# A change to a kernel

A Trainium2 kernel in raw Bass. Each change is traced through the code before it is run; then its result is given, and at the end why.

## The inputs

From the reference program:

~~~python
D_MODEL = 1024
BATCH = 1
SEQ = 256
DEPTH = 1
M_HEADS = 4
M_HEAD_DIM = D_MODEL // (2 * M_HEADS)
M_CHUNK = 64
CONV_W = 4
A_HEADS = 8
A_KV_GROUPS = 2
A_HPG = A_HEADS // A_KV_GROUPS
A_HEAD_DIM = D_MODEL // (2 * A_HEADS)
CMP_BLOCK = 32
CMP_STRIDE = 16
SEL_BLOCK = 64
SEL_TOP_N = 16
WINDOW = 512
Q_BLOCK = 128
FORCED_BONUS = 1e3
NUM_BUCKETS = 32
MAX_DISTANCE = 128
N_EXPERTS = 32
TOP_K = 4
D_EXPERT = D_MODEL
SWIGLU_LIMIT = 7.0
SWIGLU_ALPHA = 1.702
EXPERT_ROWS = 128
EPS = 1e-6
D_MIX = M_HEADS * M_HEAD_DIM + A_HEADS * A_HEAD_DIM
SPLIT_SIZES = (
    M_HEADS * M_HEAD_DIM,
    M_HEADS * M_HEAD_DIM,
    M_HEADS * M_HEAD_DIM,
    M_HEADS * M_HEAD_DIM,
    M_HEADS,
    M_HEADS,
    A_HEADS * A_HEAD_DIM,
    A_KV_GROUPS * A_HEAD_DIM,
    A_KV_GROUPS * A_HEAD_DIM,
    A_KV_GROUPS * A_HEAD_DIM,
    A_KV_GROUPS * A_HEAD_DIM,
    A_KV_GROUPS * A_HEAD_DIM,
    A_KV_GROUPS * A_HEAD_DIM,
    A_HEADS * 3,
)
D_IN = sum(SPLIT_SIZES)
DEPTH_2 = 2
def setup_inputs(seed=0):
    out = dict(first_inputs(seed))
    for name, value in second_inputs(seed + 1).items():
        if name != "x":
            out[name + "_2"] = value
    return out
def setup_inputs(seed=0):
    import zlib
    import numpy as np
    out = dict(_drawn_inputs(seed))
    spreads = {}
    factors = {'g_post_ffn': 3.16,
     'pos_cmp_k': 8.0,
     'b_router': 3.717,
     'b_up': 8.0,
     'b_down': 8.0,
     'q_norm_g_2': 8.0,
     'k_norm_g_2': 7.055,
     'lambda_q1_2': 3.279,
     'subln_g_2': 4.251,
     'b_rg_2': 8.0,
     'b_ig_2': 8.0,
     'rec_norm_g_2': 3.858,
     'norm_ffn_g_2': 3.72}
    for name, (base, spread) in spreads.items():
        noise = np.random.default_rng([zlib.crc32(name.encode()), seed]).standard_normal(out[name].shape)
        drawn = base * np.exp(spread * noise) if base else spread * noise
        out[name] = __import__('jax').numpy.asarray(drawn.astype(out[name].dtype))
    for name, factor in factors.items():
        out[name] = (out[name] * factor).astype(out[name].dtype)
    return out
~~~

## The kernel

This version passes the check below. Parts that the changes do not touch are left out, as marked.

~~~python
import math
from contextlib import ExitStack
import numpy as np
import concourse.bass as bass
from concourse import mybir
F32 = mybir.dt.float32
I32 = mybir.dt.int32
ALU = mybir.AluOpType
ACT = mybir.ActivationFunctionType
AX_X = mybir.AxisListType.X
P = 128
D = 1024
CHUNKS = D // P
S = 256
# ... lines 15 to 20 left out
AH, AG, AD = 8, 2, 64
CMP_BLOCK, CMP_STRIDE = 32, 16
NCMP = (S - CMP_BLOCK) // CMP_STRIDE + 1
# ... lines 24 to 41 left out
SLOTS, SLOT = 13, 2048
EARLY_SLOTS = 8
# ... lines 44 to 56 left out
    half = BUCKETS // 2
# ... lines 58 to 108 left out
def spread(ap, n):
    return ap.unsqueeze(1).broadcast_to([ap.shape[0], n, ap.shape[1]])
# ... lines 111 to 134 left out
def filled_before(slot):
    return sum(1 for n in range(N_EARLY) if n % EARLY_SLOTS == slot)
# ... lines 137 to 146 left out
placed listed list_turned table_ready biases_in gates_turned gates_t steps_v steps_a ada_used cmp_w_in rows_copied c_in c_turned params2_in params2_turned lam_in lam_exp lam_made lru_log""".split()
# ... lines 148 to 168 left out
def build(nc, x, c, w_ada, b_ada, g_pre_mix, g_post_mix, g_pre_ffn, g_post_ffn, w_in, b_gates, conv_qk,
# ... lines 170 to 177 left out
    pos_at = n1 + n2
    n_cols = pos_at + 64
    trel = nc.dram_tensor("bias_by_distance", (AH, 384), F32)
    with ExitStack() as ctx:
        def sb(name, shape, dt=F32, stack=ctx):
            return stack.enter_context(nc.sbuf_tensor(name, shape, dt))
        s = {n: ctx.enter_context(nc.semaphore(n)) for n in SEMS}
        slot_in = [ctx.enter_context(nc.semaphore(f"slot_in{i}")) for i in range(SLOTS)]
        pb = [ctx.enter_context(nc.psum_tensor(f"bank{i}", [P, 512], F32)) for i in range(8)]
        ring = sb("ring", [P, SLOTS, SLOT])
        cst = sb("cst", [P, cwidth])
        C = {n: cst[:, a:a + w] for n, (a, w) in cat.items()}
        PC = sb("param_cols", [P, n_cols])
        xT = sb("xT", [P, CHUNKS, T2])
        ones = sb("ones", [P, P])
        eps = sb("eps", [P, 1])
        mean_d = sb("mean_d", [P, P])
        hT = sb("hT", [P, CHUNKS, T2])
        sq = sb("sq", [P, CHUNKS, T2])
        yT = sb("yT", [P, CHUNKS, T2])
        rstd = sb("rstd", [P, T2])
        mod = sb("modulation", [P, 48])
        gt1 = sb("gt1", [P, CHUNKS])
        gt2 = sb("gt2", [P, CHUNKS])
        A2 = sb("A2", [P, CHUNKS])
        wr = sb("w_router_sb", [P, CHUNKS, E])
        brr = sb("b_router_sb", [1, E])
        lam = sb("lam", [P, L2])
        LQ = sb("lambda_q", [4, HD2])
        LK = sb("lambda_k", [4, HD2])
        lam_sum = sb("lambda_sum", [4, 2])
        lru_c = sb("lru_decay", [P, 3, 8])
        gains = sb("gains", [P, 2, L2])
        xv = xT[:, :, META:T2]
        hv, sqv, yv = hT[:, :, 0:S], sq[:, :, 0:S], yT[:, :, 0:S]
        one = ExitStack()
        b1 = lambda name, shape, dt=F32: sb(name, shape, dt, one)
        PR1 = b1("param_rows1", [n1, P])
        PR2 = b1("param_rows2", [n2, P])
        POSR = b1("pos_rows", [64, P])
        xin = yT[:].rearrange("p k n -> p (k n)")[:, 0:TT * D].rearrange("p (t d) -> p t d", t=TT)
        rbx = b1("rel_bias_sb", [BUCKETS + 1, AH])
        BG = b1("gate_bias", [MH, 2])
        wg = b1("w_gate_rows", [P, CHUNKS, 8])
        wga = b1("w_branch_gates", [P, CHUNKS, 24])
        spare = ring[:, EARLY_SLOTS:SLOTS, :].rearrange("p a n -> p (a n)")
        spare_at = [0]
        def in_spare(n):
            a = spare_at[0]
# ... lines 227 to 238 stand in the diff
        CR = b1("c_rows", [CHUNKS, P])
        sc = b1("silu_c", [P, CHUNKS])
        share = b1("share", [P, 1])
        A1 = b1("A1", [P, CHUNKS])
        GR = b1("gate_rows", [MH, 2, S])
        GW = b1("gate_work", [MH, 6, S])
        MM = b1("max_rows", [MH, 2, S])
        aC = b1("a_cols", [P, 2 * MH])
        GA = b1("branch_gates", [P, TT, 24])
        CV = b1("conv_out", [P, 8, S])
        GB = CV
        QT = b1("q_nsa", [P, 4, S])
        KD = b1("k_nsa", [P, 4, S])
        VS = b1("v_nsa", [P, 2, TT, P])
        VM = b1("v_mlstm", [P, TT, 512])
        metain = VM[0:META, :, :].rearrange("p t n -> p (t n)")
        SO = b1("sig_o", [P, 4, S])
        KC = b1("k_cmp", [P, 2, NCMP])
        VC = b1("v_cmp", [NCMP, 2, AD])
        idle_h = hT[:].rearrange("p k n -> p (k n)")
        idle_s = sq[:].rearrange("p k n -> p (k n)")
        two_of = lambda flat, a, n: flat[:, a:a + 2 * n].rearrange("p (b n) -> p b n", b=2)
        DE = b1("decay", [P, 2, 384])
        WT = two_of(idle_h, 0, 384)
        PT = idle_h[:, 0:4 * 384].rearrange("p (b n) -> p b n", b=4)
        EN = two_of(idle_s, 0, S)
        DD = two_of(idle_s, 512, S)
        PR01 = idle_s[:, 0:4 * 384].rearrange("p (b n) -> p b n", b=4)
        prob_rows = lambda pair, side: DE[:, side, :] if pair % 3 == 2 else PR01[:, 2 * (pair % 3) + side, :]
        CL = idle_s[:, 1792:1792 + 16 * NCMP].rearrange("p (a i) -> p a i", a=16)
        CM = idle_h[:, 1536:1600].rearrange("p (a i) -> p a i", a=4)
        TR = idle_h[0:AH, 0:384]
        PTC = CV[0:NCMP, :, :]
        NM = b1("neg_max", [P, 16, 2])
        SM = b1("prob_sum", [P, 16, 2])
        one.close()
        two = ExitStack()
        b2 = lambda name, shape, dt=F32: sb(name, shape, dt, two)
        E1 = 32 * BLOCKS + 1
# ... lines 278 to 318 left out
        def sync_block1(sp):
# ... lines 320 to 328 left out
            for name, src in rows.items():
                a = r1[name]
                sp.dma_start(PR1[a:a + ROWS1[name], :], src).then_inc(s["params_in"], 16)
            for a, src in ((0, pos_cmp_k), (CMP_BLOCK, pos_cmp_v)):
                for half in (0, AD):
                    sp.dma_start(POSR[a:a + CMP_BLOCK, half:half + AD], src[0]).then_inc(s["params_in"], 16)
            sp.dma_start(rbx[0:BUCKETS, :], rel_bias).then_inc(s["bias_rows_in"], 16)
            for n, (kind, j) in enumerate(EARLY):
                if n == 1:
                    sp.dma_start(cst[:, at_ident + P:cwidth], consts[:, at_ident + P:cwidth]).then_inc(s["consts_in"], 16)
                if n >= EARLY_SLOTS:
                    sp.wait_ge(*early_used(n - EARLY_SLOTS))
                sp.dma_start(slab(n % EARLY_SLOTS, CHUNKS, 256), slab_src(kind, j)).then_inc(slot_in[n % EARLY_SLOTS], 16)
        def scalar_loads(act):
# ... lines 343 to 350 left out
            for name, src in rows.items():
                a = r2[name] - n1
                act.dma_start(PR2[a:a + ROWS2[name], :], src).then_inc(s["params2_in"], 16)
            for name, src in (("q_norm_g_2", q_norm_g_2), ("k_norm_g_2", k_norm_g_2)):
                a = r2[name] - n1
                act.dma_start(PR2[a:a + L2, :].rearrange("l (two d) -> l two d", two=2), spread(src, 2)).then_inc(s["params2_in"], 16)
            act.dma_start(wr[:], w_router[0].rearrange("(k p) n -> p k n", p=P)).then_inc(s["small_in"], 16)
            act.dma_start(brr[:], b_router).then_inc(s["small_in"], 16)
            for i, (dst, src) in enumerate(((LQ, lambda_q1_2), (LK, lambda_k1_2), (LQ, lambda_q2_2), (LK, lambda_k2_2))):
                act.dma_start(dst[2 * (i // 2):2 * (i // 2) + 2, :], src).then_inc(s["small_in"], 16)
        def gpsimd_block1(pool):
            pool.memset(rbx[BUCKETS:BUCKETS + 1, :], NEG).then_inc(s["const_ready"], 1)
            pool.wait_ge(s["const_ready"], 1)
            pool.memset(ones[:], 1.0).then_inc(s["const_ready"], 1)
            pool.memset(mean_d[:], 1.0 / D).then_inc(s["const_ready"], 1)
            pool.memset(ZC[:, :, 0:3], 0.0).then_inc(s["const_ready"], 1)
            pool.memset(eps[:], EPS).then_inc(s["const_ready"], 1)
            pool.memset(share[:], 1.0 / 32).then_inc(s["const_ready"], 1)
            pool.wait_ge(s["const_ready"], 6)
            pool.wait_ge(s["consts_in"], 16)
            for h in range(MH):
                pool.wait_ge(s["decay_ready"], h + 1)
                blocks = DE[:, h % 2, 0:384].rearrange("p (b j) -> p b j", b=3)[:, 0:3:2, :]
                pool.tensor_tensor(blocks, blocks, spread(C["causal"], 2), ALU.mult).then_inc(s["decay_masked"], 1)
        def scalar_block1(act):
            st = Steps(act, s["steps_a"])
            def root(summed, bank, done):
                act.wait_ge(s[summed], 1)
                act.activation(rstd[:, 0:S], bank[:, 0:S], ACT.Sqrt, bias=eps[:]).then_inc(s[done], 1)
            act.wait_ge(s["c_turned"], 1)
            act.activation(sc[:], pb[4][:, 448:448 + CHUNKS], ACT.Sigmoid).then_inc(s["c_sig"], 1)
            act.wait_ge(s["x_turned"], 1)
            act.wait_ge(s["const_ready"], 5)
            for t in range(TT):
                for half in range(2):
                    act.activation(xT[:, 4 * half:4 * half + 4, META + P * t:META + P * t + P],
                                   pb[2 * t + half][:].rearrange("p (k n) -> p k n", k=4), ACT.Copy)
            act.activation(xT[:, :, 0:META], pb[5][:, 0:CHUNKS * META].rearrange("p (k n) -> p k n", k=CHUNKS), ACT.Copy)\
               .then_inc(s["residual_ready"], 1)
            root("norm_summed", pb[5], "var_ready")
            act.wait_ge(s["trel_made"], 1)
            act.activation(TR, pb[5][0:AH, 0:384], ACT.Copy).then_inc(s["trel_copied"], 1)
            act.wait_ge(s["trel_copied"], 1)
            act.dma_start(trel.ap(), TR).then_inc(s["trel_out"], 16)
            act.wait_ge(s["trel_out"], 16)
# ... lines 396 to 403 stand in the diff
            ins.then_inc(s["bias_ready"], 1)
            def z_wait(u):
                act.wait_ge(s["z_made"], u + 1)
            def pair(u):
                return pb[u % 4][:].rearrange("p (k n) -> p k n", k=2)
            act.wait_ge(s["small_in"], 16 * N_SMALL)
            z_wait(0)
            act.activation(GR[:, 0, :], pb[0][0:MH, 0:S], ACT.Identity, bias=BG[:, 0:1])
            act.activation(GR[:, 1, :], pb[0][0:MH, S:2 * S], ACT.Identity, bias=BG[:, 1:2]).then_inc(s["z_out"], 1)
            z_wait(1)
            act.activation(GA[:], pb[1][:, 0:48].rearrange("p (t n) -> p t n", t=2), ACT.Sigmoid).then_inc(s["z_out"], 1)
            def conv_sigmoid(j):
                act.wait_ge(s["conv_ready"], j + 1)
                if j >= 2:
                    act.wait_ge(s["qk_ready"], j - 1)
                act.activation(SG[:, j % 2, :, :], CV[:, 2 * j:2 * j + 2, :], ACT.Sigmoid).then_inc(s["conv_sig"], 1)
            for j in range(4):
                z_wait(2 + j)
                if j == 0:
                    act.wait_ge(s["const_ready"], 4)
                act.activation(ZC[:, 2 * j:2 * j + 2, 3:3 + S], pair(2 + j), ACT.Copy).then_inc(s["z_out"], 1)
            z_wait(6)
            act.activation(KCV[:], pair(6), ACT.Copy).then_inc(s["z_out"], 1)
            conv_sigmoid(0)
            z_wait(7)
            act.activation(QT[:, 0:2, :], pair(7), ACT.Copy, scale=AD ** -0.5).then_inc(s["z_out"], 1)
            z_wait(8)
            act.activation(QT[:, 2:4, :], pair(8), ACT.Copy, scale=AD ** -0.5).then_inc(s["z_out"], 1)
            conv_sigmoid(1)
            for br in range(2):
                z_wait(9 + br)
                bank = pb[(9 + br) % 4]
                for g in range(AG):
                    for half in range(2):
                        act.activation(KD[AD * half:AD * half + AD, 2 * br + g, :], bank[AD * g:AD * g + AD, 0:S], ACT.Copy)
                act.activation(VS[:, br, :, :], bank[:, S:2 * S].rearrange("p (t n) -> p t n", t=2), ACT.Copy)\
# ... lines 440 to 449 stand in the diff
                act.activation(VM[:, :, 256 * j:256 * j + 256], pair(11 + j), ACT.Copy).then_inc(s["z_out"], 1)
            conv_sigmoid(3)
            for j in range(2):
                z_wait(13 + j)
                act.activation(SO[:, 2 * j:2 * j + 2, :], pair(13 + j), ACT.Sigmoid).then_inc(s["z_out"], 1)
            act.wait_ge(s["gate_abs"], 1)
            st(act.activation(GW[:, 1, :], GW[:, 0, :], ACT.Exp))
            act.activation(GW[:, 2, :], GW[:, 1, :], ACT.Ln, bias=ones[0:MH, 0:1]).then_inc(s["gate_log"], 1)
            for h in range(MH):
                act.wait_ge(s["decay_in"], h + 1)
                act.activation(DE[:, h % 2, :], DE[:, h % 2, :], ACT.Exp, scale=-1.0).then_inc(s["decay_ready"], 1)
                act.activation(EN[:, h % 2, :], pb[h][:, S:2 * S], ACT.Exp, scale=-1.0).then_inc(s["floor_ready"], 1)
            act.wait_ge(s["cmp_logit"], 1)
            act.activation(CL[:], CL[:], ACT.Exp).then_inc(s["cmp_exp"], 1)
            act.wait_ge(s["cmp_turned"], 1)
            for b in range(4):
                ins = act.activation(PTC[:, 2 * b:2 * b + 2, :], pb[b][0:NCMP, :].rearrange("p (h n) -> p h n", h=2), ACT.Copy)
            ins.then_inc(s["cmp_pt"], 1)
            def pair_exp(p):
                act.wait_ge(s["max_ready"], p + 1)
                for side in range(2):
                    u, rows = 2 * p + side, prob_rows(p, side)
                    act.activation(rows[:, 0:P], rows[:, 0:P], ACT.Exp, bias=NM[:, u, 0:1], scale=-1.0, accum_out=SM[:, u, 0:1])
                    ins = act.activation(rows[:, P:384], rows[:, P:384], ACT.Exp, bias=NM[:, u, 1:2], scale=-1.0, accum_out=SM[:, u, 1:2])
                ins.then_inc(s["prob_ready"], 1)
            def pair_copy(p):
                act.wait_ge(s["p_turned"], p + 1)
                if p >= 2:
                    act.wait_ge(s["pv_made"], p - 1)
                for side in range(2):
                    ins = act.activation(PT[:, 2 * (p % 2) + side, :], pb[2 + side][:, 0:384], ACT.Copy)
                ins.then_inc(s["pt_ready"], 1)
                if p % 2 == 1 and p > 1:
                    heads_out(p // 2 - 1)
            def heads_out(c):
                act.wait_ge(s["pv_made"], 2 * c + 2)
                act.activation(yv[:, 4 + c, :], pb[4 + c % 2][:, 0:S], ACT.Copy).then_inc(s["ya_ready"], 1)
            for p in range(PAIRS + 1):
                if p < PAIRS:
                    pair_exp(p)
# ... lines 490 to 496 left out
            for j in range(4):
                act.wait_ge(s["y_made"], j + 1)
                act.activation(hv[:, 2 * j:2 * j + 2, :], pb[j][:].rearrange("p (k n) -> p k n", k=2), ACT.Copy).then_inc(s["y_out"], 1)
            root("y_summed", pb[4], "y_var")
            root("n2_summed", pb[5], "n2_var")
            for b in range(4):
                act.wait_ge(s["h2_turned"], b + 1)
                act.activation(h2[:, b // 2, 512 * (b % 2):512 * (b % 2) + 512], pb[b][:], ACT.Copy).then_inc(s["h2_rows"], 1)
# ... lines 505 to 511 left out
            act.activation(gtT[:], pb[5][0:E, 0:S], ACT.Copy).then_inc(s["gates_t"], 1)
        def vector_block1(dve):
            st = Steps(dve, s["steps_v"])
            tt, ts, stt = dve.tensor_tensor, dve.tensor_scalar, dve.scalar_tensor_tensor
            pc = lambda name, n: PC[:, r1[name]:r1[name] + n]
            def modulation_rows(p):
                dve.wait_ge(s["ada_used"], 2 * p + 2)
                dve.tensor_copy(MR[:, p % 2, :], pb[mod_bank(p)][:]).then_inc(s["rows_copied"], 1)
# ... lines 520 to 526 left out
            dve.wait_ge(s["params_turned"], 1)
            dve.tensor_copy(PC[:, 0:n1], pb[4][:, 0:n1])
            dve.tensor_copy(PC[:, pos_at:n_cols], pb[4][:, n1:n1 + 64]).then_inc(s["params_ready"], 1)
            modulation_rows(1)
            dve.wait_ge(s["rstd_ready"], 1)
            st(tt(sqv, xv, spread(rstd[:, 0:S], CHUNKS), ALU.mult))
            dve.wait_ge(s["cmp_bias_made"], 1)
            dve.tensor_copy(CB[:], pb[0][:, 0:240]).then_inc(s["cmp_bias_ready"], 1)
            modulation_rows(2)
            modulation_rows(3)
            dve.wait_ge(s["params_ready"], 1)
            dve.wait_ge(s["trel_out"], 16)
            dve.wait_ge(s["ada_made"], 1)
            st(tt(mod[:, 0:16], pb[4][:, MOD_AT:MOD_AT + 16], PC[:, 0:16], ALU.add))
            st(stt(A1[:], mod[:, 8:16], 1.0, pc("g_pre_mix", CHUNKS), ALU.add, ALU.mult))
            for k in range(CHUNKS):
                ts(hv[:, k, :], sqv[:, k, :], A1[:, k:k + 1], mod[:, k:k + 1], ALU.mult, ALU.add).then_inc(s["h_ready"], 1)
            def conv(j):
                dve.wait_ge(s["z_out"], 3 + j)
                cw = lambda w, ch: PC[:, r1["conv_qk"] + 8 * w + ch:r1["conv_qk"] + 8 * w + ch + 1]
                for w in (3, 2, 1, 0):
                    for ch in (2 * j, 2 * j + 1):
                        src = ZC[:, ch, w:w + S]
                        if w == 3:
                            ins = ts(CV[:, ch, :], src, cw(w, ch), None, ALU.mult)
                        else:
                            ins = stt(CV[:, ch, :], src, cw(w, ch), CV[:, ch, :], ALU.mult, ALU.add)
                    if w:
                        st(ins)
                ins.then_inc(s["conv_ready"], 1)
            def silu(j):
                dve.wait_ge(s["conv_sig"], j + 1)
                dve.wait_ge(s["conv_ready"], j + 1)
                tt(CV[:, 2 * j:2 * j + 2, :], CV[:, 2 * j:2 * j + 2, :], SG[:, j % 2, :, :], ALU.mult).then_inc(s["qk_ready"], 1)
            conv(0)
            conv(1)
            modulation_rows(4)
            conv(2)
            conv(3)
            modulation_rows(5)
# ... lines 567 to 576 stand in the diff
            silu(1)
            modulation_rows(7)
            silu(2)
            modulation_rows(8)
            f, ig = GR[:, 1, :], GR[:, 0, :]
            st(stt(GW[:, 0, :], f, -1.0, f, ALU.mult, ALU.min))
            dve.sem_inc(s["gate_abs"], 1)
            modulation_rows(9)
            silu(3)
            modulation_rows(10)
            modulation_rows(11)
            dve.wait_ge(s["gate_log"], 1)
            st(stt(GW[:, 3, :], f, 0.0, GW[:, 2, :], ALU.min, ALU.subtract))
            row1 = ones[0:MH, 0:1].broadcast_to([MH, S])
            st(dve.tensor_tensor_scan(GW[:, 4, :], row1, GW[:, 3, :], 0.0, ALU.mult, ALU.add))
            st(tt(GW[:, 5, :], ig, GW[:, 4, :], ALU.subtract))
            st(dve.tensor_tensor_scan(MM[:, 0, :], row1, GW[:, 5, :], -3.0e38, ALU.mult, ALU.max))
            tt(MM[:, 1, :], MM[:, 0, :], GW[:, 4, :], ALU.add).then_inc(s["rows_ready"], 1)
            dve.wait_ge(s["a_turned"], 1)
            dve.tensor_copy(aC[:], pb[6][:, 0:2 * MH]).then_inc(s["a_ready"], 1)
            dve.wait_ge(s["a_ready"], 1)
            dve.wait_ge(s["ada_rest_made"], 1)
            st(tt(mod[:, 16:48], pb[4][:, MOD_AT + 16:MOD_AT + 48], PC[:, 16:48], ALU.add))
            dve.wait_ge(s["params2_turned"], 1)
            dve.tensor_copy(PC[:, n1:pos_at], pb[5][:, 0:n2])
            tt(gt1[:], mod[:, 16:24], pc("g_post_mix", CHUNKS), ALU.mult)
            tt(gt2[:], mod[:, 40:48], pc("g_post_ffn", CHUNKS), ALU.mult)
            stt(A2[:], mod[:, 32:40], 1.0, pc("g_pre_ffn", CHUNKS), ALU.add, ALU.mult).then_inc(s["mod_ready"], 1)
            def decay(h):
                dve.wait_ge(s["rows_spread"], h + 1)
                if h >= 2:
                    dve.wait_ge(s["w_ready"], h - 1)
                ts(DE[:, h % 2, 0:S], pb[h][:, 0:S], aC[:, h:h + 1], 0.0, ALU.subtract, ALU.max)
                ts(DE[:, h % 2, S:384], pb[h][:, P:S], aC[:, MH + h:MH + h + 1], 0.0, ALU.subtract, ALU.max)\
                    .then_inc(s["decay_in"], 1)
            def weights(h):
                dve.wait_ge(s["qk_made"], h + 1)
                dve.wait_ge(s["decay_masked"], h + 1)
                if h >= 2:
# ... lines 616 to 638 left out
            for par in range(2):
                ins = tt(CL[:, 8 * par:8 * par + 8, :], pb[par][:, 0:120].rearrange("p (a i) -> p a i", i=NCMP),
                         CB[:, 120 * par:120 * par + 120].rearrange("p (a i) -> p a i", i=NCMP), ALU.add)
# ... lines 642 to 644 left out
            tt(CL[:], CL[:], spread_last(CM[:, 0, :], NCMP), ALU.subtract).then_inc(s["cmp_logit"], 1)
# ... lines 646 to 654 left out
            tt(CL[:], CL[:], spread_last(CM[:, 3, :], NCMP), ALU.mult).then_inc(s["cmp_prob"], 1)
# ... lines 656 to 693 left out
            st(tt(sqv, hv, spread(rstd[:, 0:S], CHUNKS), ALU.mult))
# ... lines 695 to 701 left out
            st(tt(sqv, xv, spread(rstd[:, 0:S], CHUNKS), ALU.mult))
# ... lines 703 to 732 left out
            lru = PC[:, r2["lru_L_2"]:r2["lru_L_2"] + 8]
# ... lines 734 to 736 left out
            ts(gains[:, 0, :], PC[:, r2["q_norm_g_2"]:r2["q_norm_g_2"] + L2], HD2 ** -0.5, None, ALU.mult)
            for l in range(L2):
                a = r2["subln_g_2"] + l
                ts(gains[:, 1, l:l + 1], PC[:, a:a + 1], 1.0 - LAM_INIT[l], None, ALU.mult)
# ... lines 741 to 772 left out
        def tensor_block1(pe):
            mm, tp = pe.matmul, pe.transpose
            ident = C["ident"]
            def arrive(n):
                pe.wait_ge(slot_in[n % EARLY_SLOTS], 16 * (n // EARLY_SLOTS + 1))
                return slab(n % EARLY_SLOTS, CHUNKS, 256)
            def modulation(p):
# ... lines 780 to 784 left out
                for j in (2 * p, 2 * p + 1):
                    w = arrive(EARLY_AT["ada", j])
                    for k in range(CHUNKS):
                        g = 32 * (k % 4)
                        ins = mm(bank[g:g + 32, 256 * (j % 2):256 * (j % 2) + 256], sc[:, k:k + 1].broadcast_to([P, 32]), w[:, k, :],
                                 start=(k < 4), stop=(k >= 4), skip_group_check=True)
# ... lines 791 to 823 left out
            for t in range(TT):
                for i in range(NCMP):
                    a = P * t - CMP_STRIDE * i + 224
                    dst = pb[0][:, 0:240].rearrange("p (par q hh i) -> p par q hh i", par=2, q=2, hh=4)[:, :, t, :, i]
                    ins = mm(dst, C["fwd"][0:nb, a:a + P], by_par, start=True, stop=True)
# ... lines 829 to 844 left out
                return pb[u % 4]
            def columns(dst, w, first=False):
                for k in range(CHUNKS):
                    if first:
                        pe.wait_ge(s["h_ready"], k + 1)
                    ins = mm(dst, w(k), hv[:, k, :], start=(k == 0), stop=(k == CHUNKS - 1))
                return ins
            def rows(dst, w, t):
                for k in range(CHUNKS):
                    ins = mm(dst, hv[:, k, P * t:P * t + P], w(k), start=(k == 0), stop=(k == CHUNKS - 1))
                return ins
            pe.wait_ge(s["bias_ready"], 1)
            pe.wait_ge(s["small_in"], 16 * N_SMALL)
            columns(unit(0)[0:MH, 0:S], lambda k: wg[:, k, 0:4], first=True)
            columns(pb[0][0:MH, S:2 * S], lambda k: wg[:, k, 4:8]).then_inc(s["z_made"], 1)
            for t in range(TT):
                ins = rows(unit(1)[:, 24 * t:24 * t + 24], lambda k: wga[:, k, :], t)
            ins.then_inc(s["z_made"], 1)
            def column_unit(u, j):
                w = arrive(EARLY_AT["w_in", j])
                bank = unit(u)
                for m in range(2):
                    ins = columns(bank[:, S * m:S * m + S], lambda k: w[:, k, P * m:P * m + P])
                ins.then_inc(s["z_made"], 1)
            def next_pair(j):
                if j in PAIR_AFTER:
                    p = 4 + PAIR_AFTER.index(j)
                    if p > 4:
                        modulation_columns(p - 1)
                    modulation(p)
            for j in range(7):
                column_unit(2 + j, j)
                next_pair(j)
            for br in range(2):
                w = arrive(EARLY_AT["w_in", 7 + br])
                bank = unit(9 + br)
                columns(bank[:, 0:S], lambda k: w[:, k, 0:P])
                for t in range(TT):
                    ins = rows(bank[:, S + P * t:S + P * t + P], lambda k: w[:, k, P:2 * P], t)
# ... lines 884 to 899 stand in the diff
                bank = unit(11 + j)
                for t in range(TT):
                    ins = rows(bank[:, S * t:S * t + S], lambda k: w[:, k, :], t)
                ins.then_inc(s["z_made"], 1)
                next_pair(9 + j)
            for j in range(2):
                column_unit(13 + j, 11 + j)
                next_pair(11 + j)
            modulation_columns(10)
            modulation(11)
            pe.wait_ge(s["params2_in"], 16 * N_PARAM2)
            pe.wait_ge(s["cmp_out"], 1)
            tp(pb[5][:, 0:n2], PR2[:], ident[0:n2, 0:n2]).then_inc(s["params2_turned"], 1)
            modulation_columns(11).then_inc(s["ada_rest_made"], 1)
            pe.wait_ge(s["rows_ready"], 1)
            pe.wait_ge(s["params_ready"], 1)
            for t in range(TT):
                ins = tp(pb[6][:, MH * t:MH * t + MH], GW[:, 5, P * t:P * t + P], ident[0:MH, 0:MH])
            ins.then_inc(s["a_turned"], 1)
            pe.wait_ge(s["z_out"], 15)
            for h in range(MH):
                mm(pb[h][:], C["pick"][0:MH, P * h:P * h + P], MM[:].rearrange("h a n -> h (a n)"), start=True, stop=True)\
                    .then_inc(s["rows_spread"], 1)
            pe.wait_ge(s["qk_ready"], 4)
            pe.wait_ge(s["a_ready"], 1)
            def qk(h):
                if h >= 2:
                    pe.wait_ge(s["w_ready"], h - 1)
                bank = pb[4 + h % 2]
                mm(bank[:, 0:S], CV[:, 4 + h, 0:P], CV[:, h, :], start=True, stop=True)
                mm(bank[:, S:384], CV[:, 4 + h, P:S], CV[:, h, P:S], start=True, stop=True).then_inc(s["qk_made"], 1)
            def numden(h):
                pe.wait_ge(s["w_ready"], h + 1)
                if h >= 2:
                    pe.wait_ge(s["ym_ready"], h - 1)
                bank, w = pb[6 + h % 2], WT[:, h % 2, :]
                mm(bank[:, 0:S], VM[:, 0, P * h:P * h + P], w[:, 0:S], start=True, stop=False)
                mm(bank[:, P:S], VM[:, 1, P * h:P * h + P], w[:, S:384], start=False, stop=True)
                mm(bank[:, S:2 * S], ones[:], w[:, 0:S], start=True, stop=False)
                mm(bank[:, S + P:2 * S], ones[:], w[:, S:384], start=False, stop=True).then_inc(s["num_made"], 1)
# ... lines 940 to 948 left out
            half = lambda h: slice(AD * (h % 2), AD * (h % 2) + AD)
            for h in range(AH):
                for t in range(TT):
                    a = NCMP * (4 * t + h // 2)
                    ins = mm(pb[h % 2][:, a:a + NCMP], QT[half(h), h // 2, P * t:P * t + P], KC[half(h), h // 4, :], start=True, stop=True)
            ins.then_inc(s["cmp_scored"], 1)
            pe.wait_ge(s["cmp_prob"], 1)
            for h in range(AH):
                for t in range(TT):
                    ins = tp(pb[h // 2][0:NCMP, S * (h % 2) + P * t:S * (h % 2) + P * t + P], CL[:, 8 * (h % 2) + 4 * t + h // 2, :], ident)
            ins.then_inc(s["cmp_turned"], 1)
            def scores(p):
# ... lines 961 to 963 left out
                for q, keys in ((slice(0, P), slice(0, P)), (slice(P, S), slice(0, S))):
                    for side, h in enumerate(heads_of(p)):
                        dst = score_bank(p, side)[:, 0:P] if q.start == 0 else score_bank(p, side)[:, P:384]
                        ins = mm(dst, QT[half(h), h // 2, q], KD[half(h), 2 * br + h // 4, keys], start=True, stop=True)
# ... lines 968 to 976 left out
            def values(p):
# ... lines 978 to 981 left out
                v = slice(AD * (c // 2), AD * (c // 2) + AD)
# ... lines 983 to 988 left out
                if br:
                    for side, h in enumerate(heads_of(p)):
                        ins = mm(out[side][:, 0:S], VC[:, h // 4, :], PTC[:, h, :], start=False, stop=True)
# ... lines 992 to 1003 left out
            def y_mean(j):
                pe.wait_ge(s["sq_y_ready"], j + 1)
                for k in (2 * j, 2 * j + 1):
                    ins = mm(pb[4][:, 0:S], mean_d[:], sqv[:, k, :], start=(k == 0), stop=(k == CHUNKS - 1), skip_group_check=True)
# ... lines 1008 to 1060 left out
        def sync_experts(sp):
            for j in FIRST:
                if j < EARLY_SLOTS:
                    sp.wait_ge(*early_used(max(n for n in range(N_EARLY) if n % EARLY_SLOTS == j)))
                elif j == EARLY_SLOTS:
                    sp.wait_ge(s["qk_ready"], 4)
                    sp.wait_ge(s["cmp_out"], 1)
                dst, src = expert_slab(0, j)
                sp.dma_start(dst, src).then_inc(slot_in[j], 16)
            with sp.Fori(1, E) as e:
                for j in range(EXPERT_SLABS):
                    sp.wait_ge(s["slab_used"], EXPERT_SLABS * (e - 1) + j + 1)
                    dst, src = expert_slab(e, j)
                    sp.dma_start(dst, src).then_inc(slot_in[j], 16)
            sp.wait_ge(s["table_ready"], 1)
            n = sp.value_load(table[0:1, 2, 0:1], min_val=0, max_val=ITEMS)
            with sp.If(n > 0):
                e = sp.value_load(table[0:1, 1, 0:1], min_val=0, max_val=E - 1)
                for j in range(EXPERT_SLABS):
                    sp.wait_ge(s["slab_used"], EXPERT_SLABS * (E - 1) + j + 1)
                    dst, src = expert_slab(e, j)
                    sp.dma_start(dst, src).then_inc(extra_in, 16)
                with sp.Fori(1, n) as m:
                    e = sp.value_load(table[0:1, 1, bass.ds(m, 1)], min_val=0, max_val=E - 1)
                    for j in range(EXPERT_SLABS):
                        sp.wait_ge(used2[0], EXPERT_SLABS * (m - 1) + j + 1)
                        dst, src = expert_slab(e, j)
                        sp.dma_start(dst, src).then_inc(extra_in, 16)
                sp.wait_ge(q2["acc_done"], 1)
        def tensor_pass(pe, q, used, count, arrived):
# ... lines 1091 to 1098 left out
            def scatter(i, done):
                pe.wait_ge(q["y_rows"], i + 1)
                pe.wait_ge(q["pg_rows"], i + 1)
                for k in range(4):
                    for half in range(2):
                        bank = pb[4 + 2 * half + k // 2]
                        r = slice(CAP * half, CAP * half + CAP)
                        ins = mm(bank[:, S * (k % 2):S * (k % 2) + S], ye[r, P * k:P * k + P], pgt[r, :],
                                 start=False, stop=False, skip_group_check=True)
# ... lines 1108 to 1148 left out
        def tensor_experts(pe):
# ... lines 1150 to 1153 left out
            for k in range(CHUNKS):
                pe.matmul(pb[4 + k // 2][:, S * (k % 2):S * (k % 2) + S], bdn[:, P * k:P * k + P], gtT[:],
                          start=(k % 2 == 0), stop=False, skip_group_check=True)
# ... lines 1157 to 1161 left out
        def scalar_pass(act, q, used, count):
            used_sem, used_base = used
            act.wait_ge(q["gathered"], 1)
            act.activation(xe[:], bankG[:].rearrange("p (k n) -> p k n", k=CHUNKS), ACT.Copy).then_inc(q["x_rows"], 1)
            with act.Fori(0, count) as i:
# ... lines 1167 to 1169 left out
                act.activation(xe[:], bankG[:].rearrange("p (k n) -> p k n", k=CHUNKS), ACT.Copy).then_inc(q["x_rows"], 1)
                act.wait_ge(q["pg_turned"], i + 2)
                act.wait_ge(q["scattered"], i + 1)
                act.activation(pgt[:], bankG[:, 0:S], ACT.Copy).then_inc(q["pg_rows"], 1)
                act.wait_ge(used_sem, used_base + EXPERT_SLABS * i + EXPERT_SLABS)
                act.activation(ye[:], bankY[:], ACT.Copy).then_inc(q["y_rows"], 1)
# ... lines 1176 to 1240 left out
        XR = flat_fa[:, 0:4 * (T2 + 3)].rearrange("p (k n) -> p k n", k=4)
        FSv = flat_fa[:, 0:4 * T2].rearrange("p (k n) -> p k n", k=4)
        part = lambda i: flat_fa[:, 1100 + 4 * T2 * i:1100 + 4 * T2 * (i + 1)].rearrange("p (k n) -> p k n", k=4)
        XC, GT, RG, IG = (part(i) for i in range(4))
# ... lines 1245 to 1264 left out
        def sync_block2(sp):
            with sp.Fori(0, L2) as l:
                for i in range(LAYER_SLABS):
                    if i == 6:
                        sp.wait_ge(q1["acc_done"], 1)
                        sp.wait_ge(*at("gates_made", 4 * l))
                        for r, src in enumerate((w_rg_2, w_ig_2)):
                            for half in range(2):
                                sp.dma_start(WG[HD2 * half:HD2 * half + HD2, r, :, :],
                                             src[l].rearrange("(a two) d e -> two d a e", two=2)[half]).then_inc(t2["gate_w_in"], 16)
                    sp.wait_ge(s["slab_used"], USED_BLOCK2 + LAYER_SLABS * l + i - SLOTS + 1)
                    k, n, src = layer_slab(l, i)
                    sp.dma_start(slab(i % SLOTS, k, n), src.rearrange("(k p) n -> p k n", p=P)).then_inc(slot_in[i % SLOTS], 16)
# ... lines 1278 to 1280 left out
        def tensor_block2(pe):
# ... lines 1282 to 1286 left out
            def mean_part(k, sem, count, done):
                pe.wait_ge(*at(sem, count))
                ins = mm(pb[4][:, 0:T2], ones[:], sq[:, k, :], start=(k == 0), stop=(k == CHUNKS - 1), skip_group_check=True)
# ... lines 1290 to 1293 left out
            with pe.Fori(0, L2) as l:
                def arrive(i):
                    slot, before = i % SLOTS, filled_before(i % SLOTS) + (E if i % SLOTS < EXPERT_SLABS else 0)
                    pe.wait_ge(slot_in[slot], 16 * (before + 4 * l + i // SLOTS + 1))
                    return slab(slot, 8, 256) if i < 36 else slab(slot, 11, P)
                def chunk(bank, w, m, src, made=None):
                    for k in range(CHUNKS):
                        if made:
                            pe.wait_ge(*at(made, 8 * l + k + 1))
                        ins = mm(bank[:, 0:T2], w[:, k, P * m:P * m + P], src[:, k, :], start=(k == 0), stop=(k == CHUNKS - 1))
# ... lines 1304 to 1355 left out
                def scores(h):
                    if h >= 2:
                        pe.wait_ge(*at("prob2", 4 * l + h - 1))
                    for c in range(2):
                        r = slice(HD2 * c, HD2 * c + HD2)
                        bank = pb[SCORE2_BANKS[h % 2][c]]
                        mm(bank[:, 0:P], QK[r, h, 0:P], QK[r, 4 + h, 0:P], start=True, stop=False, skip_group_check=True)
                        mm(bank[:, 0:P], ident, C["future"], start=False, stop=False, skip_group_check=True)
                        mm(bank[:, P:384], QK[r, h, P:2 * P], QK[r, 4 + h, 0:2 * P], start=False, stop=False, skip_group_check=True)
                        ins = mm(bank[:, 256:384], ident, C["future"], start=False, stop=True, skip_group_check=True)
# ... lines 1366 to 1373 left out
                def values(h):
# ... lines 1375 to 1377 left out
                    bank, a, e = pb[4], AT[:, h % 2, :], slice(P * h, P * h + P)
                    own = 32 * h + 16
                    mm(bank[:, 0:256], V2[:, 0, e], a[:, 0:256], start=True, stop=False, skip_group_check=True)
                    mm(bank[:, P:256], V2[:, 1, e], a[:, 256:384], start=False, stop=False, skip_group_check=True)
                    mm(bank[:, 256:T2], V2[:, 0, e], ATL[:, own:own + 16], start=False, stop=False, skip_group_check=True)
                    mm(bank[:, 256:T2], V2[:, 1, e], ATL[:, P + own:P + own + 16], start=False, stop=False, skip_group_check=True)
                    mm(bank[:, 256:T2], V2[0:META, 2, e], ATL[0:META, 2 * P + own:2 * P + own + 16], start=False, stop=True,
                       skip_group_check=True).then_inc(t2["o2_made"], 1)
                scores(0)
                scores(1)
                for c in range(2):
                    r = slice(HD2 * c, HD2 * c + HD2)
                    for h in range(H2):
                        mm(pb[6 + c][32 * h:32 * h + 32, 0:T2], QK[r, h, TAIL:T2], QK[r, 4 + h, :], start=True, stop=False,
                           skip_group_check=True)
                    mm(pb[6 + c][:, TAIL:T2], ident, C["future_tail"], start=False, stop=True, skip_group_check=True)\
                        .then_inc(t2["tail_scored"], 1)
                for c in range(4):
# ... lines 1396 to 1403 left out
                    for r in range(2):
                        for half in range(2):
                            q = slice(HD2 * half, HD2 * half + HD2)
# ... lines 1407 to 1479 left out
        def scalar_block2(act):
            def root(dst, src, scale):
                return act.activation(dst, src, ACT.Sqrt, bias=eps[:], scale=scale)
            for b in range(4):
                act.activation(yv[:, 2 * b:2 * b + 2, :], pb[4 + b][:].rearrange("p (k n) -> p k n", k=2), ACT.Copy).then_inc(t2["m_y"], 1)
            act.wait_ge(*at("m_summed", 1))
            root(rstd[:, 0:S], pb[0][:, 0:S], 1.0 / D).then_inc(t2["m_root"], 1)
            with act.Fori(0, L2) as l:
                act.wait_ge(*at("n_summed", l + 1))
                root(rstd[:], pb[4][:, 0:T2], 1.0 / D).then_inc(t2["n_root"], 1)
                for u in range(8):
                    act.wait_ge(*at("z2_made", 20 * l + u + 1))
                    act.activation(QK[:, u, :], pb[u % 4][:, 0:T2], ACT.Copy).then_inc(t2["z2_out"], 1)
# ... lines 1493 to 1495 left out
                for j in range(2):
                    act.wait_ge(*at("z2_made", 20 * l + 9 + 2 * j))
                    act.activation(V2[:, 0:2, 256 * j:256 * j + 256], pb[2 * j][:].rearrange("p (t n) -> p t n", t=2), ACT.Copy)\
                       .then_inc(t2["z2_out"], 1)
                    act.wait_ge(*at("z2_made", 20 * l + 10 + 2 * j))
                    act.activation(V2[0:META, 2, 256 * j:256 * j + 256], pb[1 + 2 * j][0:META, 0:256], ACT.Copy)\
                       .then_inc(t2["z2_out"], 1)
                for u in range(12, 20):
                    act.wait_ge(*at("z2_made", 20 * l + u + 1))
                    dst = XR[:, u - 12, 3:3 + T2] if u < 16 else GT[:, u - 16, :]
                    act.activation(dst, pb[u % 4][:, 0:T2], ACT.Copy).then_inc(t2["z2_out"], 1)
# ... lines 1507 to 1522 left out
                for c in range(4):
                    act.wait_ge(*at("gates_made", 4 * l + c + 1))
                    act.activation(RG[:, c, :], pb[GATE_BANKS[c % 2][0]][:, 0:T2], ACT.Sigmoid, bias=PC[:, bass.ds(r2["b_rg_2"] + 4 * l + c, 1)])
                    act.activation(IG[:, c, :], pb[GATE_BANKS[c % 2][1]][:, 0:T2], ACT.Sigmoid, bias=PC[:, bass.ds(r2["b_ig_2"] + 4 * l + c, 1)])\
                       .then_inc(t2["gates_sig"], 1)
                act.wait_ge(*at("tail_turned", l + 1))
                act.activation(ATL[:, 0:2 * P], pb[2][:, 0:2 * P], ACT.Copy)
                act.activation(ATL[0:META, 2 * P:384], pb[2][0:META, 2 * P:384], ACT.Copy).then_inc(t2["tail_t"], 1)
                exps(1)
                for h in range(H2):
# ... lines 1533 to 1535 left out
                    act.activation(AT[:, h % 2, :], pb[2][:, 0:384], ACT.Copy).then_inc(t2["at2"], 1)
# ... lines 1537 to 1540 left out
                    act.activation(yT[:, h, :], bank, ACT.Copy)
# ... lines 1542 to 1566 left out
            for b in range(4):
                act.wait_ge(*at("x_out", b + 1))
                act.activation(outb[:, b // 2, 512 * (b % 2):512 * (b % 2) + 512], pb[b][:], ACT.Copy).then_inc(t2["rows_out"], 1)
        def vector_block2(dve):
# ... lines 1571 to 1578 left out
            st(tt(sqv, yv, spread(rstd[:, 0:S], CHUNKS), ALU.mult))
# ... lines 1580 to 1589 left out
            with dve.Fori(0, L2) as l:
                st = Steps(dve, t2["steps2"], first + VECTOR_STEPS * l)
                col = lambda name, k: PC[:, bass.ds(r2[name] + k, 1)]
# ... lines 1593 to 1607 left out
                for r in range(2):
                    half, part_ = QK[:, 4 * r:4 * r + 4, :], sq[:, 4 * r:4 * r + 4, :]
                    dve.wait_ge(*at("qk_normed", 2 * l + r + 1))
                    st(tt(part_, half, spread(C["cos"], 4), ALU.mult))
# ... lines 1612 to 1618 left out
                for w in (3, 2, 1, 0):
                    for c in range(4):
                        src = XR[:, c, w:w + T2]
                        cw = col("conv_w_2", 16 * l + 4 * w + c)
                        if w == 3:
                            ins = ts(XC[:, c, :], src, cw, col("conv_b_2", 4 * l + c), ALU.mult, ALU.add)
                        else:
                            ins = stt(XC[:, c, :], src, cw, XC[:, c, :], ALU.mult, ALU.add)
# ... lines 1627 to 1641 left out
                def mix(h):
# ... lines 1643 to 1646 left out
                    for t in range(2):
                        a = slice(0, P) if t == 0 else slice(P, 384)
                        ins = ts(PB[:, h % 2, 0, a], PB[:, h % 2, 0, a], sums[:, t:t + 1], None, ALU.mult)
                    st(ins)
                    for t in range(2):
                        a = slice(0, P) if t == 0 else slice(P, 384)
# ... lines 1653 to 1733 left out
        block = ctx.enter_context(nc.Block())
        @block.sync
# ... lines 1736 to 1739 left out
        @block.gpsimd
        def _(pool):
            gpsimd_block1(pool)
        @block.scalar
# ... lines 1744 to 1748 left out
        @block.vector
# ... lines 1750 to 1753 left out
        @block.tensor
# ... lines 1755 to 1782 left out
~~~

## The check

Each version is built for the chip and then run in the instruction-level simulator with its race detector on. The run must end, and the outputs must be finite and agree with the reference within bounds. A version can fail by a data race, a semaphore race, a deadlock, NaN or inf, wrong values, a read of memory that it has not written, or a refusal by the build. The simulator fills memory that was never written with NaN and refuses most reads of bytes that still belong to an earlier tile.

## Change 1, to the kernel above

~~~diff
--- before.py
+++ after.py
@@ -227,12 +227,14 @@
             spare_at[0] += n
             assert spare_at[0] <= (SLOTS - EARLY_SLOTS) * SLOT
             return spare[:, a:a + n]
-        WCK = in_spare(CMP_BLOCK * AD).rearrange("p (l e) -> p l e", l=CMP_BLOCK)
-        WCV = in_spare(CMP_BLOCK * AD).rearrange("p (l e) -> p l e", l=CMP_BLOCK)
+        PAIRS_L = CMP_STRIDE // 2
+        WCK = in_spare(CMP_BLOCK * AD // 2).rearrange("p (m e) -> p m e", e=AD)
+        WCV = in_spare(CMP_BLOCK * AD // 2).rearrange("p (m e) -> p m e", e=AD)
         ZC = in_spare(8 * (3 + S)).rearrange("p (k n) -> p k n", k=8)
         SG = in_spare(4 * S).rearrange("p (a k n) -> p a k n", a=2, k=2)
         KCV = in_spare(2 * S).rearrange("p (k n) -> p k n", k=2)
-        KP = in_spare(4 * S).rearrange("p (k a n) -> p k a n", k=2, a=2)
+        KP = in_spare(4 * S).rearrange("p (k a g j m) -> p k a g j m", k=2, a=2, g=AG, m=PAIRS_L)
+        in_spare((SLOTS - EARLY_SLOTS - 1) * SLOT - spare_at[0])
         MR = in_spare(2 * 512).rearrange("p (a n) -> p a n", a=2)
         BQ = b1("bias_tiles", [P, AH, S])
         CB = b1("cmp_bias", [P, 2 * TT * 4 * NCMP])
@@ -396,8 +398,7 @@
             skewed = bass.AP(trel, 0, [[1, P], [384, AH], [1, S]])
             act.dma_start(GB[:], skewed).then_inc(s["bias_read"], 16)
             for dst, src in ((WCK, w_cmp_k), (WCV, w_cmp_v)):
-                for half in (0, AD):
-                    act.dma_start(dst[half:half + AD, :, :], src[0].rearrange("l d e -> d l e")).then_inc(s["cmp_w_in"], 16)
+                act.dma_start(dst, src[0].rearrange("(m odd) d e -> (odd d) m e", odd=2)).then_inc(s["cmp_w_in"], 16)
             act.wait_ge(s["bias_turned"], 1)
             for b in range(4):
                 ins = act.activation(BQ[:, 2 * b:2 * b + 2, :], pb[b][:].rearrange("p (h n) -> p h n", h=2), ACT.Copy)
@@ -440,10 +441,10 @@
                    .then_inc(s["z_out"], 1)
             conv_sigmoid(2)
             act.wait_ge(s["cmp_made"], 1)
+            for half in range(2):
+                act.activation(KC[AD * half:AD * half + AD, :, :], pb[5][0:AD, 0:AG * NCMP].rearrange("e (g j) -> e g j", g=AG), ACT.Copy)
             for g in range(AG):
-                for half in range(2):
-                    act.activation(KC[AD * half:AD * half + AD, g, :], pb[5 + g][0:AD, 0:NCMP], ACT.Copy)
-                ins = act.activation(VC[:, g, :], pb[5 + g][0:NCMP, 32:32 + AD], ACT.Copy)
+                ins = act.activation(VC[:, g, :], pb[6][32 * g:32 * g + NCMP, 0:AD], ACT.Copy)
             ins.then_inc(s["cmp_out"], 1)
             for j in range(2):
                 z_wait(11 + j)
@@ -567,10 +568,13 @@
             dve.wait_ge(s["z_out"], 7)
             for kv in range(2):
                 for half in range(2):
-                    a = pos_at + CMP_BLOCK * kv + CMP_STRIDE * half
-                    ins = tt(KP[:, kv, half, :].rearrange("p (j r) -> p j r", r=CMP_STRIDE),
-                             KCV[:, kv, :].rearrange("p (j r) -> p j r", r=CMP_STRIDE),
-                             spread(PC[:, a:a + CMP_STRIDE], S // CMP_STRIDE), ALU.add)
+                    for g in range(AG):
+                        rows_g = slice(AD * g, AD * g + AD)
+                        for odd in range(2):
+                            a = pos_at + CMP_BLOCK * kv + CMP_STRIDE * half + odd
+                            data = KCV[rows_g, kv, :].rearrange("p (j m odd) -> p j m odd", m=PAIRS_L, odd=2)[:, :, :, odd]
+                            ins = tt(KP[AD * odd:AD * odd + AD, kv, half, g, :, :], data,
+                                     spread(PC[rows_g, a:a + CMP_STRIDE - 1:2], S // CMP_STRIDE), ALU.add)
             ins.then_inc(s["kcv_ready"], 1)
             silu(0)
             modulation_rows(6)
@@ -884,16 +888,15 @@
                 ins.then_inc(s["z_made"], 1)
                 next_pair(7 + br)
             pe.wait_ge(s["kcv_ready"], 1)
-            pe.wait_ge(s["cmp_w_in"], 16 * 4)
-            for kv in range(2):
-                for g in range(AG):
-                    for l in range(CMP_BLOCK):
-                        half, r = l // CMP_STRIDE, l % CMP_STRIDE
-                        data = KP[AD * g:AD * g + AD, kv, half, :].rearrange("p (j r) -> p j r", r=CMP_STRIDE)[:, half:half + NCMP, r]
-                        if kv == 0:
-                            ins = mm(pb[5 + g][0:AD, 0:NCMP], WCK[AD * g:AD * g + AD, l, :], data, start=(l == 0), stop=(l == 31))
-                        else:
-                            ins = mm(pb[5 + g][0:NCMP, 32:32 + AD], data, WCV[AD * g:AD * g + AD, l, :], start=(l == 0), stop=(l == 31))
+            pe.wait_ge(s["cmp_w_in"], 16 * 2)
+            for half in range(2):
+                for m in range(PAIRS_L):
+                    i = PAIRS_L * half + m
+                    block = KP[:, :, half, :, half:half + NCMP, m]
+                    mm(pb[5][0:AD, 0:AG * NCMP], WCK[:, i, :], block[:, 0, :, :], start=(i == 0), stop=(i == CMP_STRIDE - 1))
+                    for g in range(AG):
+                        ins = mm(pb[6][32 * g:32 * g + NCMP, 0:AD], block[:, 1, g, :], WCV[:, i, :], start=(i == 0), stop=(i == CMP_STRIDE - 1),
+                                 skip_group_check=True)
             ins.then_inc(s["cmp_made"], 1)
             for j in range(2):
                 w = arrive(EARLY_AT["w_in", 9 + j])
~~~

### Trace

1. Hunks in order.
   - Allocation: `WCK`/`WCV` shrink from 2048 to 1024 elements each, `KP` becomes six-dimensional, and padding goes before `MR`.
   - Scalar DMA: two DMAs replace four on `cmp_w_in`.
   - Scalar evacuation: `KC` comes from bank 5, `VC` from bank 6 at partitions 0 and 32.
   - Vector: 16 adds replace 4, de-interleaving even and odd rows into partition halves of `KP`.
   - Tensor: K=128 matmuls, 16 steps, in banks 5 and 6, with the wait at 32.

2. Do the spare bytes still fit?
   - WCK 0..1024, WCV 1024..2048, ZC (8*259 = 2072) to 4120, SG to 5144, KCV to 5656, KP to 6680.
   - The padding is 4*2048 - 6680 = 1512, positive, so MR sits at 8192..9216, against a limit of 10240.
   - The old MR sat at 8728..9752. Both places lie in ring slot 12.
   - Everything else now lies in slots 8 to 11.

3. Could an expert load into slots 8 to 11 overtake a reader?
   - `sync_experts` waits for `qk_ready` 4 and `cmp_out` 1 at slot 8.
   - ZC is read by `conv`, SG by `silu`, and the fourth `silu` gives `qk_ready` 4.
   - KCV is read by the adds before `kcv_ready`. KP, WCK and WCV are read by the compression matmuls before `cmp_made`, which precedes `cmp_out`.
   - MR is read late, by `modulation_columns(11)`, but its slot is the one it had before. Its relation to later loads does not move.

4. Weight DMA.
   - `"(m odd) d e -> (odd d) m e"` on [32, 64, 64]: `odd` has stride 4096 and d has stride 64 with count 64, so 64*64 = 4096 and the group merges into one dimension of 128.
   - The source is [128, 16, 64] and so is the destination. Partition 64*odd+d, entry i holds w[2i+odd, d, :].
   - The destination partition is dim 0 alone, and the innermost run is 64 fp32.
   - Two DMAs of 16 give 32, and the wait is `16 * 2`. Both are required, so no partial count can satisfy it. No other printed line waits on `cmp_w_in`.

5. KP shape: 2*2*2*16*8 = 1024 = 4*S, with j = 16.
   - First trip kv=0, half=0, g=0, odd=0: `data` is [64, 16, 8] with steps 16 and 2. `PC[rows_g, a:a+15:2]` names a, a+2 .. a+14, eight columns, spread to [64, 16, 8]. The output is [64, 16, 8].
   - Middle, kv=0, half=1, g=1, odd=0: a = pos_at+16, inputs on partitions 64..127, output on 0..63.
   - Last, kv=1, half=1, g=1, odd=1: a = pos_at+32+16+1, last column pos_at+63, the final one of the 64.
   - Strided slicing that rounds up is already relied on in `[:, 0:3:2, :]`, which must give two blocks.

6. Is an add whose output is on other partitions than its inputs legal?
   - The Trainium skill's VectorE page tracks the start quadrants of inputs and outputs separately. Its hang needs two SBUF inputs starting in different quadrants. Here both inputs use `rows_g`, so that case does not arise.
   - POSR was loaded into both column halves, so PC on partitions 64..127 holds the same d values and the group 1 addend is correct.
   - PC was written on the same queue and `dve.wait_ge(s["params_ready"], 1)` comes earlier. KCV is covered by `z_out` 7.

7. Does KP fully cover what the matmuls read?
   - Each (kv, half, g) is written for odd 0 and 1, hence 128 partitions and all j, m.
   - The only increment is on the sixteenth add, in the VectorE queue, which is strict FIFO.

8. Matmul mathematics.
   - half=0, m=0: i=0, j from 0 to 14, rows l=0 and 1. Product w[0]·KP(even) + w[1]·KP(odd), one K=128 contraction.
   - half=0, m=7: i=7, l=14 and 15.
   - half=1, m=0: i=8, l=16 and 17; j from 1 to 15 gives position 16(j'+1)+0, which is window offset 16.
   - half=1, m=7: i=15, l=30 and 31, `stop` true since CMP_STRIDE-1 = 15.
   - All 32 rows are summed once, and `start` occurs only at i=0.

9. Operand shapes for K.
   - The stationary operand `WCK[:, i, :]` is [128, 64]; the moving one is [128, 2, 15] with steps 128 and 8, 30 elements; the output is [64, 30].
   - Could the builder object to [2, 15] against 30? The element counts agree and the order is g outer, j inner on both sides. No printed line shows a stricter comparison, so this stays a residual uncertainty.
   - One bank, 30 fp32 columns, is within the limit.

10. V side.
    - Stationary is `block[:, 1, g, :]`, [128, 15]; moving is `WCV[:, i, :]`, [128, 64]; output is `pb[6][32g:32g+15, 0:64]`.
    - Could the start of g=1 destroy g=0's partial sum? The two groups alternate in one bank. The skill's PSUM page states that `first_mm` clears the bank only in the 32-partition quadrants written. g=0 writes quadrant 0 and g=1 quadrant 1, so each clears its own bits. `skip_group_check=True` handles the group check.
    - Both tiles begin at row 0 and differ only in column tile, start partition 0 or 32. The row-tile collision does not apply.
    - The K group open in bank 5 is in another bank.

11. Evacuation.
    - The last matmul, i=15 g=1, carries `cmp_made`. MATMULs complete in program order, so bank 5 is finished too.
    - KC is [64, 2, 15] from `"e (g j) -> e g j"`, twice, for both partition halves. `VC[:, g, :]` is [15, 64] from partitions 0 and 32.
    - All ScalarE reads precede or carry `cmp_out`. The next printed bank 5 write, `tp(pb[5][:, 0:n2]...)`, waits for it, and the bank 6 write `tp(pb[6]...)` comes later on the same queue.

12. Might a modulation bank collide now?
    - `mod_bank` is left out. Banks 5 and 6 were both used by the old compression too, on partitions 0..63, so quadrants 0 and 1 of bank 6 are not new territory, and the waits around `next_pair` are unchanged.

13. Removed waits: none except the 64 turned into 32. `kcv_ready`, `cmp_made` and `cmp_out` keep one increment each. No cycle appears.

14. Weighing: no fault follows from the printed lines. The riskiest new access is the alternating pair of groups in bank 6, closed by the 32-partition offset `pb[6][32 * g:32 * g + NCMP, 0:AD]`. After it comes the shape question of step 9. The forecast is that the version passes.

Verdict before the run: it passes the check (chance of passing: 84 in 100).

### Result

The version passed the check. It also gave the right result on a Trainium2 chip.

## Why change 1 passed

A near version failed with a data race:

~~~text
RaceCondition: Single-core race (core 0)
WRITE(ring) without proper synchronization with prior op READ(ring) which is PE instruction #616, but this WRITE is only synchronized with PE instructions through #614. The current op is SDMA packets on HWDGE queue of SP (qSPDynamicHW) engines 0,1,2,3,4,5,6,7,8,9,10,11,12,13,14,15 (#64 on engine 0).
Prior Instruction I-3924 :  PE Matmult wait:S[rows_copied]>=12 out=[dt.float32@bank4_set+444:[[512, 128], [1, 1]]] in=[dt.float32@share_set:[[1, 128], [1, 1]], dt.float32@ring_set+23576:[[26624, 128], [1, 128]]] start_tensor_calc=True stop_tensor_calc=True tile_size=(128, 128) tile_position=(0, 0) 
[cut]
~~~

From that version to this one:

~~~diff
--- before.py
+++ after.py
@@ -235,4 +235,5 @@
         KCV = in_spare(2 * S).rearrange("p (k n) -> p k n", k=2)
         KP = in_spare(4 * S).rearrange("p (k a g j m) -> p k a g j m", k=2, a=2, g=AG, m=PAIRS_L)
+        in_spare((SLOTS - EARLY_SLOTS - 1) * SLOT - spare_at[0])
         MR = in_spare(2 * 512).rearrange("p (a n) -> p a n", a=2)
         BQ = b1("bias_tiles", [P, AH, S])
~~~

The risk is where `MR` lands once `WCK` and `WCV` shrink by 1024 elements each. The six buffers before `MR`, `KP` included, total 1024 + 1024 + 2072 + 1024 + 512 + 1024 = 6680. Without the padding, `MR` covers spare elements 6680 to 7704, which is ring slot 11. The message's read at `ring_set+23576` is 16384 + 6680 + 512: the second `MR` row, read by a matmul that waits for `rows_copied` 12, so likely that of `modulation_columns(11)`. The SP load at slot 8 waits only for `qk_ready` 4 and `cmp_out` 1, and the early-slab waits do not cover this read either: the message puts the write behind PE instructions through #614, while the reader is #616. The written slot is not named; slot 11 is likely.

`in_spare((SLOTS - EARLY_SLOTS - 1) * SLOT - spare_at[0])` skips 1512 elements, so `MR` starts at spare 8192, ring 24576, the first element of slot 12. The passing kernel before the change had `MR` at 8728 to 9752, also slot 12, and that placement protected it. Slot 12's first reload comes in `sync_block2`, behind a wait on `slab_used`. The deciding rule comes from the code's waits and the message: a slot reloaded behind those waits may hold nothing read after them.

The trace in hindsight. The forecast was right. Steps 2 and 3 decided it: they place `MR` at 8192..9216, keep it in slot 12 as before, and list the last readers of everything in slots 8 to 11. Step 14 names the bank 6 groups as riskiest, while the near version broke on the `MR` placement that step 3 had closed. Step 3 on the late `MR` read and step 12 on `mod_bank` rest on left-out lines; the message supports the former. The run settles the doubt of step 9: the builder took the [2, 15] moving operand against 30 output columns. It also settles the partition-shifted adds of step 6 and the alternating groups of step 10, on the simulator and, by the correct chip result, on the chip.

To carry over. When buffers packed into a reused ring shrink, recompute the slot of every buffer placed after them, and check each one's last reader against the waits that guard that slot's next load.
